# A change to a kernel

A Trainium2 kernel in raw Bass. Each change is traced through the code before it is run; then its result is given, and at the end why.

## The inputs

From the reference program:

~~~python
D_MODEL = 1024
BATCH = 1
SEQ = 256
DEPTH = 1
N_MIXERS = 2
EPS = 1e-6
ATT_Q_HEADS = 16
ATT_KV_HEADS = 4
ATT_GROUP = ATT_Q_HEADS // ATT_KV_HEADS
ATT_HEAD_DIM = 64
WINDOW = 128
ATT_BLOCK = 128
REL_BUCKETS = 32
REL_MAX_DIST = 128
RET_HEADS = 4
RET_QK_DIM = D_MODEL // RET_HEADS
RET_V_DIM = 2 * RET_QK_DIM
RET_CHUNK = 128
ROPE_BASE = 10000.0
FFN_HIDDEN = -(-8 * D_MODEL // (3 * 256)) * 256
DEPTH_2 = 2
GRID_W = 64
CTX_LEN = 256
LN_EPS = 1e-5
HEAD_DIM = 64
N_HEADS_A = D_MODEL // (2 * HEAD_DIM)
V_DIM = 2 * HEAD_DIM
QK_W = N_HEADS_A * 2 * HEAD_DIM
V_W = N_HEADS_A * V_DIM
ATTN_OUT = V_W
ATTN_SCALE = HEAD_DIM ** -0.5
Q_BLOCK = 128
ROPE_AXIS_PAIRS = HEAD_DIM // 4
CHUNK = 128
SGU_GROUPS = 4
SGU_W = D_MODEL // 2
SGU_GC = SGU_W // SGU_GROUPS
AB_IN = 2 * QK_W + V_W + 2 * SGU_W
AB_OUT = ATTN_OUT + SGU_W
AB_SPLITS = [QK_W, 2 * QK_W, 2 * QK_W + V_W, 2 * QK_W + V_W + SGU_W]
POOL_WINDOWS = (2, 4, 8, 16)
N_POOL_GROUPS = len(POOL_WINDOWS)
P_HEADS = 8
def setup_inputs(seed=0):
    out = dict(first_inputs(seed))
    for name, value in second_inputs(seed + 1).items():
        if name != "x":
            out[name + "_2"] = value
    return out
def setup_inputs(seed=0):
    import zlib
    import numpy as np
    out = dict(_drawn_inputs(seed))
    spreads = {}
    factors = {'att_sink': 64.0,
     'mix_norm_pre': 3.535,
     'mix_norm_post': 2.702,
     'ffn_norm_post': 3.246,
     'ada_b_2': 2.995,
     'diff_lam_2': 5.476,
     'diff_norm_g_2': 23.652,
     'sgu_ln_g_2': 22.225,
     'sgu_ln_b_2': 45.488,
     'sgu_b_2': 7.431,
     'pool_scale_2': 4.878}
    for name, (base, spread) in spreads.items():
        noise = np.random.default_rng([zlib.crc32(name.encode()), seed]).standard_normal(out[name].shape)
        drawn = base * np.exp(spread * noise) if base else spread * noise
        out[name] = __import__('jax').numpy.asarray(drawn.astype(out[name].dtype))
    for name, factor in factors.items():
        out[name] = (out[name] * factor).astype(out[name].dtype)
    return out
~~~

## The kernel

This version passes the check below. Parts that the changes do not touch are left out, as marked.

~~~python
from contextlib import ExitStack
import numpy as np
import concourse.bass as bass
from concourse import mybir
F32 = mybir.dt.float32
F32R = mybir.dt.float32r
U32 = mybir.dt.uint32
I32 = mybir.dt.int32
ALU = mybir.AluOpType
ACT = mybir.ActivationFunctionType
X = mybir.AxisListType.X
D = 1024
EPS = 1e-6
LN_EPS = 1e-5
ALPHA = 4.0 ** 0.25
HID = 2816
# ... lines 17 to 24 stand in the diff
    def __init__(self, e):
        self.e, self.seen = e, {}
    def wait_ge(self, sem, value):
        if self.seen.get(id(sem), 0) < value:
            self.e.wait_ge(sem, value)
            self.seen[id(sem)] = value
def vada(m):
    return m + 1 + min(max(m - 23, 0), 8)
def quarters(n):
    return 8 if IN <= n < AO and 4 <= WIN_ORDER[n - IN] < 12 else 4
def make_plan():
    plan = []
    P = lambda *t: plan.append(t)
# ... lines 38 to 41 left out
    def ada(*ms):
        for m in ms:
            P("lda", m)
            P("ada", m)
# ... lines 46 to 61 left out
    def row(w, h, b):
        if h == 0:
            P("rowv", w)
        else:
            P("rowp", w, h - 1, b)
            P("rowa", w, h - 1, b)
# ... lines 68 to 108 left out
    for n in range(22):
# ... lines 110 to 121 left out
        if 0 <= n - 2 < 16:
            P("an", n - 2)
        if n in adas:
            ada(adas[n])
# ... lines 126 to 133 left out
        elif n == 18:
            P("mod", 2, 0)
            P("gc")
        if n < 16:
            P("as", n)
        if n >= 19:
# ... lines 140 to 149 stand in the diff
    split(FI + 1)
    at = {2 * k: 24 + k for k in range(8)} | {18: 32, 20: 33}
    for i in range(22):
        n = FI + i
        P("ldw", n + 2)
        if i < 3:
            row(1, i, 3)
        if i in at:
            ada(at[i])
        if i == 16:
            mod(3, 3)
            mod(4, 3)
        gemm(n, bank(low))
# ... lines 163 to 182 stand in the diff
    for c in range(8):
        xt(2, c, 4 + c % 4)
    split(IN + 1)
    def products():
        group, rope, pend = 0, 0, None
        for i in range(16):
            n, tile = IN + i, WIN_ORDER[i]
            for q in range(quarters(n)):
# ... lines 191 to 195 left out
                if q == 3:
                    P("evac", n, b, rope)
# ... lines 198 to 211 left out
    def step(b):
        while due:
            mod(due.pop(), b)
        m = next(steps, None)
        if m is not None:
            ada(m)
            if m in mods:
                due.append(mods[m])
    def turn_head(h, b):
        P("xp", 4, h, b)
        P("xt", 4, h, b)
        P("xl", 4, h)
# ... lines 224 to 236 left out
    for k in range(20):
        if k < 8:
            xt(3, k, k % 4)
        if k == 8:
            P("lam")
            P("gn8")
# ... lines 243 to 294 stand in the diff
        pass
    for _ in part(5):
        pass
# ... lines 298 to 300 left out
    def route(ly, t, h):
# ... lines 302 to 304 left out
        for piece in range(1, 6):
            P("rt", ly, t, h, piece)
            if piece == 5:
                ready.add((ly, t, h))
# ... lines 309 to 482 left out
class Places:
    def __init__(self, plan):
        self.at, count = {}, {}
        self.bank, self.ev, self.rs, self.rn = {}, {}, {}, {}
# ... lines 487 to 491 left out
        for kind, *a in plan:
# ... lines 493 to 498 left out
            if kind == "evac":
                n = a[0]
                if not (FI <= n < FO and (n - FI) % 2):
                    ev += 1
                self.ev[n] = ev
                if n >= IN and WIN_ORDER[n - IN] < 8:
# ... lines 505 to 509 left out
            if kind in ("xt", "gate"):
                uses += 1
                self.use[name] = uses
                if kind == "xt":
                    halves[a[1] % 2] += 1
                    self.turned_by[name] = halves[a[1] % 2]
# ... lines 516 to 522 stand in the diff
                rn += 1
                self.rn[name] = rn
            if kind in ("tt", "btp"):
# ... lines 526 to 554 left out
def build(nc, I, out):
    ctx = ExitStack()
    with ctx:
        BASE = 16512
        plan = make_plan()
        nth = Places(plan)
        where = tenants(plan)
        def at(name, kb, shape, dt=F32):
# ... lines 563 to 572 left out
        XS = at("XS", 0, [128, 2, D])
        H = at("H", 8, [128, 2, D])
        R = [at(f"R{i}", 16 + 4 * i, [128, D]) for i in range(6)]
# ... lines 576 to 578 left out
        ACC = at("ACC", 44, [128, 2048])
        junk = at("junk", 60, [128, 1024])[:, :]
# ... lines 581 to 593 left out
        ACX = at("ACX", 190, [128, 2048])
# ... lines 595 to 618 left out
        ones, one8 = sb("ones", [128, 128]), sb("one8", [128, 8])
# ... lines 620 to 622 left out
        MC = [sb(f"MC{i}", [128, 48]) for i in range(3)]
        MX = sb("MX", [128, 16])
        G1c, G2c, G2c2 = sb("G1c", [128, 16]), sb("G2c", [128, 8]), sb("G2c2", [128, 16])
        GN, tiny = sb("GN", [128, 1]), sb("tiny", [128, 1])
        SZ = sb("SZ", [128, 16])
        bs, mv = sb("bs", [128, 2, 2, 6]), sb("mv", [128, 2, 2])
        st = sb("st", [128, 64])
# ... lines 630 to 637 left out
        lam = st[:, 16:17]
        PS = ctx.enter_context(nc.psum_tensor("PS", [128, 8, 512], F32))
# ... lines 640 to 655 left out
        def yb(t):
            return PS[:, 4 + 2 * t:6 + 2 * t, :].rearrange("p a b -> p (a b)")
# ... lines 658 to 665 left out
        units = [(s2, i, t) for s2 in range(2) for i in range(4) for t in range(2)]
        order = [(t, hd) for hd in range(8) for t in range(2)]
        d_cp, d_x, d_sm, d_sm2, d_tab, d_sk, d_td, d_be = (sem("d_" + n) for n in (
            "cp", "x", "sm", "sm2", "tab", "sk", "td", "be"))
        d_ctx, d_lam, d_gn, d_r5, d_r1, d_k, d_out = (sem("d_" + n) for n in (
            "ctx", "lam", "gn", "r5", "r1", "k", "out"))
        d_slot = [sem(f"d_slot{k}") for k in range(len(WS))]
        d_gath = {k: sem(f"d_gath{k}") for k in RING}
        g_init, g_an, g_gn8 = (sem("g_" + n) for n in ("init", "an", "gn8"))
        (p_small, p_mod, p_xt, p_bias, p_part, p_y, p_as, p_at, p_ao, p_row, p_rope, p_ds, p_dt, p_do, p_gate, p_tt,
         p_pq, p_rt, p_dg, p_pi, p_band, p_grp, p_po) = (sem("p_" + n) for n in (
             "small", "mod", "xt", "bias", "part", "y", "as", "at", "ao", "row", "rope", "ds", "dt", "do", "gate",
             "tt", "pq", "rt", "dg", "pi", "band", "grp", "po"))
        p_x = sem("p_x")
        (a_cs, a_sq, a_rt, a_nm, a_hi, a_xtm, a_xth, a_ev, a_ff, a_as, a_at, a_ao, a_rv, a_row, a_lam, a_gsq, a_ds,
         a_dt, a_ob, a_tt, a_pq, a_ex, a_ge, a_cg, a_dg, a_pi, a_band, a_grp) = (sem("a_" + n) for n in (
# ... lines 682 to 692 stand in the diff
            k, n, _ = where[name]
            return WS[k], d_gath[k] if name[0] == "ga" else d_slot[k], 16 * (n + 1)
        def vacated(name):
# ... lines 696 to 717 left out
        XTS = [(H, XH, XL, G1c, MC[0]), (H, XH, XL, G2c, MC[0][:, 24:32]), (XS, XH, XL, G1c, MC[1]),
# ... lines 719 to 745 left out
        def _(e):
            w = Once(e)
            for kind, *a in plan:
# ... lines 749 to 756 left out
                elif kind in ("ldw", "lda", "ldq", "ldp"):
# ... lines 758 to 764 left out
                    elif kind == "lda":
                        m = a[0]
                        src = I["ada_w"][0] if m < 24 else I["ada_w_2"][m // 24 - 1]
# ... lines 768 to 827 left out
        def _(e):
            w = Once(e)
            for kind, *a in plan:
# ... lines 831 to 858 left out
                elif kind == "gn8":
                    w.wait_ge(v_gn, 1)
                    w.wait_ge(g_init, 4)
                    e.tensor_scalar(gn8[:, :], zero8[:, :], GN[:, 0:1], None, ALU.add).then_inc(g_gn8, 1)
# ... lines 863 to 873 left out
                        d_gath[k], 16)
        @block.scalar
        def _(e):
# ... lines 877 to 910 stand in the diff
                    z = slice(1024 * i, 1024 * i + 1024)
                    w.wait_ge(arrived, count)
                    if n >= 2:
                        w.wait_ge(p_part, n - 1)
                    act(WH[n % 2][:, z], d[:, z], ACT.Copy).then_inc(a_hi, 1)
                elif kind == "xt":
                    i, c, b = a
                    src, dh, dl, scale, bias = XTS[i]
                    u = nth.use["xt", i, c] - 1
                    z = XT[:, u % 3, :]
                    if c % 2:
                        w.wait_ge(p_xt, nth("xp", i, c))
                        if i == 4:
                            w.wait_ge(g_gn8, 1)
                        else:
                            w.wait_ge(v_g, 1 if i == 0 else 2) if i < 2 else w.wait_ge(v_s12, i - 1)
# ... lines 927 to 933 left out
                    if i == 3:
                        w.wait_ge(v_add, 4)
                    act(dh[:, c, :], z, ACT.Copy).then_inc(a_xth, 1)
                elif kind == "evac":
                    n = a[0]
                    b = a[1] if len(a) > 1 else nth.bank[n]
                    if n < IN:
                        w.wait_ge(p_part, n + 1)
                    elif quarters(n) == 8:
                        w.wait_ge(p_x, nth.dual[n])
                    else:
                        w.wait_ge(p_part, n + 1)
                    if n < WO and QKV_ORDER[n] < 4:
                        for m in range(2):
                            o = QT[:, 2 * QKV_ORDER[n] + m, :].rearrange("p (t n) -> p t n", t=2)[:, :, ::-1]
                            q = act(o, PS[:, b, m * 256:(m + 1) * 256].rearrange("p (t n) -> p t n", t=2), ACT.Copy,
                                    scale=0.125)
# ... lines 951 to 985 left out
                elif kind == "evc":
                    n, b = a
                    tile = WIN_ORDER[n - IN]
                    w.wait_ge(p_part, n + 1)
                    if tile < 8:
                        h = 2 * (tile - 4)
                        act(K2[:, h:h + 2, 0:256], two(b), ACT.Copy).then_inc(a_ev, 1)
                    else:
                        z = slice((tile - 8) * 256, (tile - 7) * 256)
                        act(V2[:, 0:2, z], two(b), ACT.Copy).then_inc(a_ev, 1)
# ... lines 996 to 1003 left out
                elif kind == "at":
# ... lines 1005 to 1008 left out
                    act(PTb[n % 2][:, :, :], PS[:, 2, :].rearrange("p (j k) -> p j k", j=4), ACT.Copy).then_inc(
                        a_at, 1)
                elif kind == "ao":
                    n = a[0]
                    s2, i, t = units[n]
                    w.wait_ge(p_ao, n + 1)
                    act(chunk(AOH, 4 * s2 + i, t), PS[:, 3, 0:128][:, ::-1], ACT.Copy).then_inc(a_ao, 1)
                elif kind == "rowv":
                    r = a[0]
                    col, dst, via, plus = ROWS[r]
                    if r < 2:
                        w.wait_ge(v_gc, 2)
# ... lines 1021 to 1027 stand in the diff
                        w.wait_ge(v_x, nth("x", 1))
                    elif r == 9:
                        w.wait_ge(v_x, nth("x", 5))
                    elif r:
                        w.wait_ge(p_row, 2 * r)
                    act(heads(via), col.unsqueeze(2).to_broadcast([128, 8, 128]), ACT.Identity,
                        bias=ones[:, 0:1] if plus else 0.0).then_inc(a_rv, 1)
                elif kind == "rowa":
                    r, q, b = a
                    w.wait_ge(p_row, 2 * r + q + 1)
                    if r == 1:
                        w.wait_ge(a_row, 2)
                    elif r == 2:
                        w.wait_ge(v_add, 2)
# ... lines 1042 to 1045 left out
                    elif r == 9:
                        w.wait_ge(v_rn, nth.rn["brn", 1])
                    act(ROWS[r][1][:, q * 512:(q + 1) * 512], PS[:, b, :], ACT.Copy).then_inc(a_row, 1)
                elif kind == "lam":
                    w.wait_ge(v_lam, 1)
                    act(st[:, 18:20], st[:, 18:20], ACT.Exp).then_inc(a_lam, 1)
                elif kind == "gn" and a[0] == 1:
                    w.wait_ge(v_gm, 1)
                    w.wait_ge(v_rope, 8)
                    for t in range(2):
                        if t:
                            w.wait_ge(a_gsq, 1)
                        act(RO[0][:, :], gv[:, t, :], ACT.Square, bias=st[:, 8 + t:9 + t],
                            accum_out=st[:, 10 + t:11 + t]).then_inc(a_gsq, 1)
                    sqrt_of(st[:, 10:12], nth.rs["gn", 1])
                elif kind == "gate":
                    g = a[0]
# ... lines 1063 to 1069 stand in the diff
                    if n < 3:
                        for s, k in y_free:
                            w.wait_ge(s, k)
# ... lines 1073 to 1097 stand in the diff
                    t = a[-1]
                    sqrt_of(mv[:, t, 1:2], nth.rs[(kind, *a)])
                elif kind in ("tt", "bte"):
                    ly, t = a if kind == "tt" else (None, a[0])
                    scale, bias = (G2c2[:, 0:8], G2c2[:, 8:16]) if kind == "tt" else (G1c, MC[2])
                    for half in range(2) if kind == "tt" else (a[1],):
# ... lines 1104 to 1106 left out
                        if kind == "tt":
                            w.wait_ge(v_sc, ly + 1)
                            if ly == 0:
                                w.wait_ge(p_part, 65)
# ... lines 1111 to 1119 left out
                elif kind == "pqe":
# ... lines 1121 to 1123 left out
                    act(PQ[:, 4 * s4 + i, lo:hi], PS[:, b, lo:hi], ACT.Copy).then_inc(a_pq, 1)
                elif kind == "rt" and a[3] == 3:
# ... lines 1126 to 1128 left out
                    act(g, g, ACT.Exp, accum_out=mg[:, 0:1]).then_inc(a_ex, 1)
                elif kind == "tail":
# ... lines 1131 to 1136 left out
                    act(CG[:, j:j + 1], CF[:, j:j + 1], ACT.Copy, scale=GT[t][:, j:j + 1]).then_inc(a_cg, 1)
# ... lines 1138 to 1155 left out
        def _(e):
            w = Once(e)
            own = Count()
            def rstd(z, n, eps, place):
                e.tensor_scalar(z, z, 1.0 / n, eps, ALU.mult, ALU.add).then_inc(v_ms, 1)
                w.wait_ge(a_rt, place)
                e.reciprocal(z, z).then_inc(v_rs, 1)
                w.wait_ge(v_rs, place)
            def res_norm(name, t, y, row):
                n = nth.rn[name]
                e.tensor_tensor(H[:, t, :], y, row[:, :], ALU.mult).then_inc(v_rb, 1)
                w.wait_ge(v_rb, n)
                if name == ("rn", 0, t):
                    w.wait_ge(p_xt, nth("xp", 2, 7))
                e.scalar_tensor_tensor(out=XS[:, t, :], in0=XS[:, t, :], scalar=ALPHA, in1=H[:, t, :],
                                       op0=ALU.mult, op1=ALU.add).then_inc(v_own, 1)
                w.wait_ge(v_own, own.up())
                e.bn_stats(bs[:, t, 0, :], XS[:, t, 0:512])
                e.bn_stats(bs[:, t, 1, :], XS[:, t, 512:1024]).then_inc(v_own, 1)
                w.wait_ge(v_own, own.up())
                e.bn_aggr(mv[:, t, :], bs[:, t, :, :]).then_inc(v_own, 1)
                w.wait_ge(v_own, own.up())
                z = mv[:, t, 1:2]
                place = nth.rs[name]
                e.tensor_scalar(z, z, LN_EPS, None, ALU.add).then_inc(v_ms, 1)
                w.wait_ge(a_rt, place)
                e.reciprocal(z, z).then_inc(v_rs, 1)
                w.wait_ge(v_rs, place)
                e.tensor_scalar(XS[:, t, :], XS[:, t, :], mv[:, t, 0:1], z, ALU.subtract, ALU.mult).then_inc(v_rn, 1)
            def affine(dst, src, grow, brow):
                e.tensor_tensor(dst, src, grow[:, :], ALU.mult).then_inc(v_own, 1)
# ... lines 1187 to 1191 left out
            for kind, *a in plan:
# ... lines 1193 to 1200 left out
                elif kind == "bias":
                    w.wait_ge(d_sk, 16)
                    e.tensor_scalar(SK[:, :], SK[:, :], -1.0, None, ALU.mult).then_inc(v_sk, 1)
                    w.wait_ge(p_bias, 1)
# ... lines 1205 to 1235 stand in the diff
                    both = 24 <= m < 32
                    w.wait_ge(arrived, count)
                    w.wait_ge(a_cs, 1)
                    for x in range(2 if both else 1):
                        dst, col = (ACX, 16) if x else (ACC, 0 if m < 24 else 8)
                        sc = CS[:, col + m % 8:col + m % 8 + 1]
                        if m % 8 == 0:
                            if m:
                                w.wait_ge(p_mod, m // 8 + (1 if m > 24 else 0))
                            if m == 24:
                                w.wait_ge(p_part, FI)
                            e.tensor_scalar(dst[:, :], d[:, :], sc, None, ALU.mult).then_inc(v_ada, 1)
                        else:
                            w.wait_ge(v_ada, vada(m - 1) - (1 - x if both else 0))
                            e.scalar_tensor_tensor(out=dst[:, :], in0=d[:, :], scalar=sc, in1=dst[:, :], op0=ALU.mult,
                                                   op1=ALU.add).then_inc(v_ada, 1)
                elif kind == "mod":
# ... lines 1253 to 1259 left out
                    e.tensor_tensor(dst, PS[:, b, 0:16], bias, ALU.add).then_inc(v_mod, 1)
# ... lines 1261 to 1266 left out
                elif kind == "g":
                    if a[0] == 1:
                        w.wait_ge(v_mod, 1)
                        e.scalar_tensor_tensor(out=G1c[:, 0:8], in0=MC[0][:, 8:16], scalar=1.0, in1=C1[:, c_mp:c_mp + 8],
                                               op0=ALU.add, op1=ALU.mult).then_inc(v_g, 1)
                    else:
                        w.wait_ge(v_mod, 3)
                        e.scalar_tensor_tensor(out=G2c[:, :], in0=MC[0][:, 32:40], scalar=1.0, in1=C1[:, c_fp:c_fp + 8],
                                               op0=ALU.add, op1=ALU.mult).then_inc(v_g, 1)
# ... lines 1276 to 1279 left out
                elif kind == "xt":
                    i, c, b = a
                    src, dh, dl, scale, bias = XTS[i]
# ... lines 1283 to 1299 left out
                elif kind == "evac":
                    n = a[0]
                    if FI <= n < FO and (n - FI) % 2:
# ... lines 1303 to 1307 left out
                        e.tensor_tensor(z[:, :], z[:, :], PS[:, b, :], ALU.mult).then_inc(v_ff, 1)
                        h = GH[:, 2 * g:2 * g + 2, :].rearrange("p a b -> p (a b)")
                        w.wait_ge(a_ff, g + 1)
                        e.tensor_tensor(GL[:, 2 * g:2 * g + 2, :].rearrange("p a b -> p (a b)"), z[:, :], h.bitcast(F32),
                                        ALU.subtract).then_inc(v_ffl, 1)
# ... lines 1313 to 1331 left out
                elif kind == "an":
# ... lines 1333 to 1335 left out
                    e.tensor_tensor(z[:, 8:10], z[:, 4:6], z[:, 6:8], ALU.add).then_inc(v_own, 1)
                    w.wait_ge(v_own, own.up())
                    e.reciprocal(z[:, 10:12], z[:, 8:10]).then_inc(v_an, 1)
                elif kind == "aol":
                    n = a[0]
                    s2, i, t = units[n]
                    w.wait_ge(a_ao, n + 1)
                    e.tensor_tensor(chunk(AOL, 4 * s2 + i, t), PS[:, 3, 0:128][:, ::-1],
                                    chunk(AOH, 4 * s2 + i, t).bitcast(F32), ALU.subtract).then_inc(v_ao, 1)
                elif kind == "gc":
                    w.wait_ge(v_mod, 2)
# ... lines 1347 to 1362 stand in the diff
                    e.tensor_tensor(lp[:, 64:128], lamb[:, 128:192], lamb[:, 192:256], ALU.mult).then_inc(v_own, 1)
                    w.wait_ge(v_own, own.up())
                    e.tensor_reduce(st[:, 18:20], lp.rearrange("p (a b) -> p a b", a=2), X, ALU.add).then_inc(v_lam, 1)
                    w.wait_ge(a_lam, 1)
                    e.tensor_tensor(lam, st[:, 19:20], st[:, 18:19], ALU.subtract).then_inc(v_own, 1)
                    w.wait_ge(v_own, own.up())
                    e.tensor_scalar(lam, lam, -0.2, None, ALU.add).then_inc(v_lam, 1)
                    w.wait_ge(v_small, 2)
                    e.tensor_scalar(GN[:, :], C2[:, c_dn:c_dn + 1], 0.8, None, ALU.mult).then_inc(v_gn, 1)
                elif kind == "rope2":
# ... lines 1373 to 1378 left out
                    e.tensor_tensor(dst, two(4), sinT.unsqueeze(1).to_broadcast([128, 2, 256]),
                                    ALU.mult).then_inc(v_rp, 1)
                    w.wait_ge(v_rp, i + 1)
                    e.tensor_tensor(dst, dst, x, ALU.add).then_inc(v_rope, 1)
                elif kind == "gn":
# ... lines 1384 to 1390 left out
                    elif i == 1:
                        m, q = st[:, 8:10], st[:, 10:12]
                        e.tensor_scalar(m, m, -1.0 / 512, None, ALU.mult).then_inc(v_gm, 1)
                        w.wait_ge(a_gsq, 2)
                        rstd(q, 512, LN_EPS, nth.rs["gn", 1])
                    else:
                        t = i - 2
                        x = gv[:, t, :]
                        e.tensor_scalar(x, x, st[:, 8 + t:9 + t], st[:, 10 + t:11 + t], ALU.add, ALU.mult).then_inc(v_own, 1)
# ... lines 1400 to 1403 left out
                        e.tensor_tensor(x, x, lnr[:, 512:1024], ALU.add).then_inc(v_gvn, 1)
                elif kind == "gate":
                    g = a[0]
                    u = nth.use["gate", g] - 1
# ... lines 1408 to 1410 left out
                    for t in range(2):
                        q = e.tensor_tensor(x[:, t * 128:(t + 1) * 128], PS[:, b, t * 128:(t + 1) * 128], bsr[:, g, :],
                                            ALU.add)
                    q.then_inc(v_gb, 1)
                    w.wait_ge(v_gb, g + 1)
# ... lines 1416 to 1422 stand in the diff
                    if n >= 3:
                        w.wait_ge(p_dt, n - 2)
                    e.tensor_reduce(z[:, 0:2], PS[:, 0:2, :], X, ALU.max, negate=True).then_inc(v_own, 1)
                    w.wait_ge(v_own, own.up())
                    e.tensor_scalar(z[:, 0:2], z[:, 0:2], 0.125, None, ALU.mult).then_inc(v_dm, 1)
                elif kind == "dn":
                    n = a[0]
                    z = st[:, 24 + 8 * (n % 3):32 + 8 * (n % 3)]
                    E0, E1 = Eb[2 * (n % 3)][:, :], Eb[2 * (n % 3) + 1][:, :]
                    w.wait_ge(a_ds, 2 * n + 2)
                    e.reciprocal(SZ[:, n:n + 1], z[:, 2:3])
                    e.reciprocal(z[:, 5:6], z[:, 3:4]).then_inc(v_own, 1)
                    w.wait_ge(v_own, own.up())
                    w.wait_ge(v_lam, 2)
                    e.scalar_tensor_tensor(out=z[:, 6:7], in0=z[:, 5:6], scalar=z[:, 2:3], in1=lam, op0=ALU.mult,
                                           op1=ALU.mult).then_inc(v_own, 1)
                    w.wait_ge(v_own, own.up())
                    e.scalar_tensor_tensor(out=E0, in0=E1, scalar=z[:, 6:7], in1=E0, op0=ALU.mult,
                                           op1=ALU.add).then_inc(v_dn, 1)
                elif kind == "hs":
# ... lines 1443 to 1445 left out
                    w.wait_ge(v_dn, 4 * p + 4)
# ... lines 1447 to 1449 left out
                    e.tensor_scalar(z, z, 1.0 / 128, LN_EPS, ALU.mult, ALU.add).then_inc(v_ms, 1)
                elif kind == "hs2":
                    p = a[0]
                    z, sz = st[:, 48 + 4 * (p % 2):52 + 4 * (p % 2)], SZ[:, 4 * p:4 * p + 4]
                    place = nth.rs["hs", p]
                    w.wait_ge(a_rt, place)
                    e.reciprocal(z, z).then_inc(v_rs, 1)
                    w.wait_ge(v_rs, place)
# ... lines 1458 to 1509 left out
                elif kind in ("tt", "bte"):
                    t = a[1] if kind == "tt" else a[0]
                    for half in range(2) if kind == "tt" else (a[1],):
                        if not nth.on_dve(kind, t, half):
                            continue
                        if kind == "tt":
                            w.wait_ge(p_tt, nth.tt_p["tt", *a, half])
                            scale, bias = G2c2[:, 0:8], G2c2[:, 8:16]
# ... lines 1518 to 1522 left out
                        else:
                            w.wait_ge(p_tt, nth.tt_p["btp", t, half])
                            scale, bias = G1c, MC[2]
# ... lines 1526 to 1557 left out
                elif kind == "rt":
                    ly, t, h, piece = a
                    place = nth("rt", ly, t, h, max(piece, 1))
# ... lines 1561 to 1642 left out
        def _(e):
            w = Once(e)
            free = {b: [] for b in range(8)}
# ... lines 1646 to 1679 left out
            def out_part(n, i, r, nk, x, q):
# ... lines 1681 to 1693 left out
                if 2 * i + 2 == nk and q == 1:
                    p.then_inc(p_y, 1)
# ... lines 1696 to 1698 left out
            def xin(i, t):
# ... lines 1700 to 1702 left out
                w.wait_ge(a_xth, nth.use["gate", i - 8])
                w.wait_ge(v_xtl, nth.use["gate", i - 8])
                return chunk(GSH, i - 8, t), chunk(GSL, i - 8, t)
            for kind, *a in plan:
# ... lines 1707 to 1717 left out
                elif kind == "bias":
# ... lines 1719 to 1721 left out
                    free[3] = [(v_bias, 1)]
                elif kind == "modp":
                    s, b = a
                    src = ACX if s == 4 else ACC
# ... lines 1726 to 1728 left out
                    for j in range(16):
                        p = e.matmul(PS[:, b, j:j + 1], src[:, j * 128:(j + 1) * 128], ones[:, 0:1],
                                     start=True, stop=True)
                    p.then_inc(p_mod, 1)
                    free[b] = [(v_mod, s + 1)]
                elif kind == "xp":
# ... lines 1735 to 1742 stand in the diff
                        w.wait_ge(d_ctx, 16)
                    else:
                        w.wait_ge(v_hs, c // 2 + 1)
                    take(b)
                    for t in range(2):
                        x = OB[c // 2 % 2][:, 2 * (c % 2) + t, :] if i == 4 else src[:, t, c * 128:(c + 1) * 128]
                        p = e.transpose(PS[:, b, t * 128:(t + 1) * 128], x, ident)
                    p.then_inc(p_xt, 1)
                    free[b] = [(a_xtm if c % 2 else v_xtm, nth.turned_by["xt", i, c])]
                elif kind == "gq":
# ... lines 1753 to 1759 left out
                    elif n < FI:
                        c = 4 * (n - WO) + 4
                        w.wait_ge(a_ao, c)
                        w.wait_ge(v_ao, c)
                        p = out_part(n, n - WO, n - WO, 8, both(AOH, AOL), q)
                    elif n < FO:
# ... lines 1766 to 1769 left out
                        half = (n - FI) % 2
                        free[b] = [(v_ff, (n - FI) // 2 + 1)] if half else [(a_ev, nth.ev[n])]
                    elif n < IN:
                        w.wait_ge(a_ff, 11)
                        w.wait_ge(v_ffl, 11)
                        p = out_part(n, n - FO, n - FO, 22, both(GH, GL), q)
                    elif n < AO:
# ... lines 1777 to 1782 left out
                            p.then_inc(p_x, 1)
                        free[b] = [(a_ev, nth.evc[n] if q > 3 else nth.ev[n])]
                    else:
# ... lines 1786 to 1794 stand in the diff
                    w.wait_ge(a_ev, nth.ev[5 if s2 else 2])
                    for j in range(2):
                        hp = slice(64 * j, 64 * j + 64)
# ... lines 1798 to 1801 left out
                    free[0], free[1] = [(v_as, 2 * n + 1)], [(v_as, 2 * n + 2)]
# ... lines 1803 to 2067 left out
~~~

## The check

Each version is built for the chip and then run in the instruction-level simulator with its race detector on. The run must end, and the outputs must be finite and agree with the reference within bounds. A version can fail by a data race, a semaphore race, a deadlock, NaN or inf, wrong values, a read of memory that it has not written, or a refusal by the build. The simulator fills memory that was never written with NaN and refuses most reads of bytes that still belong to an earlier tile. The race detector takes semaphore waits and drains, with what follows from them, as order. Queue order serves between TensorE's matmuls and transposes, except in the row-tile case below; on another engine it does not order a compute instruction's write after an earlier compute instruction's read, whatever the distance. It also counts as data races, when nothing orders them, two engines on one PSUM bank and 32-partition quadrant, reads included; two matmuls from different row tiles of one tiling mode into one bank and quadrant; and two Pool instructions in which different Q7 cores both read or both write the same 16 partitions, the cores being counted from each operand's start partition. A wait on an engine's compute instruction covers its earlier compute instructions. Most reads of SBUF or PSUM bytes last written under another tensor's name are refused, padding included.

## Change 1, to the kernel above

~~~diff
--- before.py
+++ after.py
@@ -17,8 +17,8 @@
 NEG = -1e30
 QKV, WO, FI, FO, IN, AO, END = 0, 6, 10, 32, 43, 59, 65
 QKV_ORDER = [0, 1, 4, 5, 2, 3]
-WIN_ORDER = [0, 4, 8, 1, 5, 9, 14, 2, 6, 10, 15, 3, 7, 11, 12, 13]
-AO_ORDER = [0, 1, 4, 5, 2, 3]
+WIN_ORDER = [0, 4, 8, 1, 5, 9, 2, 6, 10, 3, 7, 11, 14, 15, 12, 13]
+AO_ORDER = [0, 1, 2, 4, 5, 3]
 MOD_SLICE = [0, 1, 2, 3, 3, 4, 5, 6, 7, 8]
 RING = list(range(2, 11)) + [13, 14, 15]
 class Once:
@@ -140,10 +140,9 @@
             row(0, n - 19, 1)
     P("ldw", FI + 1)
     gemm(WO + 3)
-    P("rms", 1)
-    P("addn", 0)
-    P("rms", 2)
-    P("normed", 1)
+    P("post", 0, 0)
+    P("post", 0, 1)
+    P("pre")
     P("g", 2)
     for c in range(8):
         xt(1, c, bank(low))
@@ -163,20 +162,18 @@
         P("evac", n)
         split(n + 2)
     P("s12")
-    at = {0: 34, 1: 35, 2: 36, 3: 37, 4: 38, 5: 39, 8: 40, 9: 41}
+    at = {0: [34], 1: [35], 2: [36], 3: [37], 4: [38], 5: [39], 8: [40, 41], 9: [42]}
     for i in range(11):
         n = FO + i
         P("ldw", n + 2)
-        if i in at:
-            ada(at[i])
+        ada(*at.get(i, []))
         if i == 7:
             mod(5, 3)
         gemm(n)
         if i < 10:
             split(n + 2)
-    ada(42)
-    P("rms", 3)
-    P("addn", 1)
+    P("post", 1, 0)
+    P("post", 1, 1)
     P("ring3")
     P("ldctx")
     P("ldlam")
@@ -243,52 +240,62 @@
         if k % 5 == 4:
             step(5)
         next(g)
-    norms = {9: 0, 10: 1, 11: 2, 12: 3}
-    gates = {(13, 0): 0, (13, 4): 1, (14, 2): 2, (14, 4): 3}
-    for n in range(16):
-        for k in range(6):
-            if k == 0 and n:
-                P("dt", n - 1)
-                if n >= 4 and n % 4 == 1:
+    norms = {(14, 2): 0, (15, 0): 1, (15, 4): 2, (16, 0): 3}
+    gates = {(16, 3): 0, (16, 4): 1, (17, 1): 2, (17, 3): 3}
+    units = range(16)
+    for n in range(18):
+        for k in range(5):
+            if k == 0:
+                if n - 2 in units:
+                    P("do", n - 2)
+            elif k == 1:
+                if n in units:
+                    P("ds", n)
+                if n - 2 in units:
+                    P("dc", n - 2)
+            elif k == 2:
+                if n - 1 in units:
+                    P("dt", n - 1)
+                if n in units:
+                    P("dm", n)
+                if n > 4 and n % 4 == 1:
+                    P("hs", n // 4 - 1)
+            elif k == 3:
+                if n - 1 in units:
+                    P("da", n - 1)
+                if n in units:
+                    P("de", n)
+                if n > 4 and n % 4 == 1:
+                    P("hq", n // 4 - 1)
+                if n > 5 and n % 4 in (2, 3):
+                    turn_head(2 * ((n - 6) // 4) + n % 4 - 2, 4 if n < 14 else 3)
+            else:
+                if n in units:
+                    P("dn", n)
+                if n > 4 and n % 4 == 1:
                     P("hs2", n // 4 - 1)
-            elif k == 1:
-                P("ds", n)
-            elif k == 3 and n:
-                P("do", n - 1)
-                if n % 4 == 0:
-                    P("hs", n // 4 - 1)
-            elif k == 4:
-                P("dn", n)
-            elif k == 5:
-                if n >= 4 and n % 4 in (1, 2):
-                    turn_head(2 * (n // 4 - 1) + n % 4 - 1, 4 if n < 13 else 3)
-                if n in norms:
-                    P("gn", norms[n])
-            if k == 2 or k == 5 and n % 2:
-                step(5 if n < 13 else 2)
-            if n in (6, 7, 8) and k == 2:
+            if k == 4 or k == 0 and n % 2:
+                step(5 if n < 15 else 2)
+            if n in (6, 7, 8) and k == 4:
                 row(2, n - 6, 5)
+            if (n, k) in norms:
+                P("gn", norms[n, k])
             if (n, k) in gates:
-                P("gate", gates[n, k], 2)
-            if k < 5 or n >= 4:
-                next(g)
-    P("dt", 15)
+                P("gate", gates[n, k], k % 2)
+            if (n, k) == (17, 0):
+                P("rowv", 3)
+            if n == 17 and k in (2, 4):
+                row(3, k // 2, k // 2 - 1)
+            next(g)
+    turn_head(6, 2)
     next(g)
-    step(0)
-    P("do", 15)
-    P("hs", 3)
-    next(g)
-    P("rowv", 3)
-    row(3, 1, 0)
-    next(g)
-    row(3, 2, 1)
-    P("hs2", 3)
+    turn_head(7, 3)
     P("rowv", 4)
     next(g)
-    turn_head(6, 2)
     row(4, 1, 0)
-    turn_head(7, 3)
+    next(g)
     row(4, 2, 1)
+    next(g)
     P("fold", 0)
     P("sc", 0)
     for _ in g:
@@ -516,7 +523,7 @@
             if kind in ("xl", "gate"):
                 lows += 1
                 assert self.use[("xt", *a) if kind == "xl" else name] == lows
-            if kind in ("rms", "hs", "rn", "brn", "frn") or name == ("gn", 1):
+            if kind in ("rms", "pre", "post", "hs", "rn", "brn", "frn") or name == ("gn", 1):
                 rs += 1
                 self.rs[name] = rs
             if kind in ("rn", "brn", "frn"):
@@ -682,11 +689,11 @@
              "cs", "sq", "rt", "nm", "hi", "xtm", "xth", "ev", "ff", "as", "at", "ao", "rv", "row", "lam", "gsq",
              "ds", "dt", "ob", "tt", "pq", "ex", "ge", "cg", "dg", "pi", "band", "grp"))
         (v_own, v_small, v_ms, v_rs, v_nm, v_ada, v_mod, v_lo, v_g, v_xtm, v_xtl, v_sk, v_bias, v_as, v_am, v_ad, v_an,
-         v_ao, v_gc, v_nb, v_add, v_ff, v_ffl, v_s12, v_rp, v_rope, v_lam, v_gn, v_gm, v_gvn, v_gb, v_gx, v_dm, v_dn,
+         v_ao, v_gc, v_nb, v_adh, v_add, v_ff, v_ffl, v_s12, v_rp, v_rope, v_lam, v_gn, v_gm, v_gvn, v_gb, v_gx, v_dm, v_dn,
          v_hs, v_fold, v_sc, v_rb, v_rn, v_tt, v_r7, v_sub, v_ei, v_gt, v_h, v_x, v_cols, v_dot) = (
              sem("v_" + n) for n in (
                  "own", "small", "ms", "rs", "nm", "ada", "mod", "lo", "g", "xtm", "xtl", "sk", "bias", "as", "am",
-                 "ad", "an", "ao", "gc", "nb", "add", "ff", "ffl", "s12", "rp", "rope", "lam", "gn", "gm", "gvn",
+                 "ad", "an", "ao", "gc", "nb", "adh", "add", "ff", "ffl", "s12", "rp", "rope", "lam", "gn", "gm", "gvn",
                  "gb", "gx", "dm", "dn", "hs", "fold", "sc", "rb", "rn", "tt", "r7", "sub", "ei", "gt", "h",
                  "x", "cols", "dot"))
         def slot(*name):
@@ -877,34 +884,56 @@
             w = Once(e)
             def act(o, i, f, **kw):
                 return e.activation(o, i, f, **kw)
-            def sqrt_of(z, n):
+            def sqrt_of(z, n, scale=1.0):
                 w.wait_ge(v_ms, n)
-                act(z, z, ACT.Sqrt).then_inc(a_rt, 1)
+                act(z, z, ACT.Sqrt, scale=scale).then_inc(a_rt, 1)
             for kind, *a in plan:
                 if kind == "init":
                     w.wait_ge(v_small, 1)
                     act(CS[:, :], C1[:, 0:24], ACT.Silu).then_inc(a_cs, 1)
                 elif kind == "rms":
-                    r = a[0]
                     w.wait_ge(g_init, 2)
                     act(tiny[:, :], ones[:, 0:1], ACT.Sqrt)
-                    if r == 0:
-                        w.wait_ge(d_x, 16)
-                    elif r == 2:
-                        w.wait_ge(v_add, 2)
+                    w.wait_ge(d_x, 16)
+                    act(junk, XS[:, 0, :], ACT.Square, accum_out=st[:, 0:1]).then_inc(a_sq, 1)
+                    sqrt_of(st[:, 0:2], nth.rs["rms", 0])
+                elif kind == "normed":
+                    w.wait_ge(v_rs, nth.rs["rms", 0])
+                    act(H[:, 0, :], XS[:, 0, :], ACT.Copy, scale=st[:, 0:1]).then_inc(a_nm, 1)
+                elif kind == "post":
+                    r, t = a
+                    o, done = 56 + 4 * r + 2 * t, 1 + 7 * r + 2 * t
+                    if t == 0:
+                        act(tiny[:, :], ones[:, 0:1], ACT.Sqrt)
+                        w.wait_ge(p_y, r + 1)
                     else:
-                        w.wait_ge(p_y, r // 2 + 1)
+                        w.wait_ge(p_part, IN if r else FI)
                     if r:
-                        w.wait_ge(a_sq, r)
-                    if r == 3:
                         w.wait_ge(p_row, 4)
-                    act(junk, XS[:, 0, :] if r % 2 == 0 else yb(0), ACT.Square,
-                        accum_out=st[:, 2 * r:2 * r + 1]).then_inc(a_sq, 1)
-                    sqrt_of(st[:, 2 * r:2 * r + 2], nth.rs["rms", r])
-                elif kind == "normed":
-                    i = a[0]
-                    w.wait_ge(v_rs, nth.rs["rms", 2 * i])
-                    act(H[:, 0, :], XS[:, 0, :], ACT.Copy, scale=st[:, 4 * i:4 * i + 1]).then_inc(a_nm, 1)
+                    for i in range(2):
+                        w.wait_ge(a_sq, done + i)
+                        if i:
+                            w.wait_ge(v_nb, 4 * r + 2 * t + 1)
+                        act(junk[:, 512 * i:512 * i + 512], PS[:, 4 + 2 * t + i, :], ACT.Square,
+                            accum_out=st[:, o + i:o + i + 1]).then_inc(a_sq, 1)
+                    sqrt_of(st[:, o:o + 1], nth.rs["post", r, t], 1.0 / D)
+                elif kind == "pre":
+                    w.wait_ge(v_add, 1)
+                    w.wait_ge(a_sq, 5)
+                    act(junk, XS[:, 0, :], ACT.Square, accum_out=st[:, 2:3]).then_inc(a_sq, 1)
+                    for i in range(2):
+                        if i:
+                            w.wait_ge(v_add, 2)
+                        else:
+                            w.wait_ge(v_adh, 2)
+                        w.wait_ge(a_sq, 6 + i)
+                        act(junk[:, 512 * i:512 * i + 512], XS[:, 1, 512 * i:512 * i + 512], ACT.Square,
+                            accum_out=st[:, 3 + i:4 + i]).then_inc(a_sq, 1)
+                    sqrt_of(st[:, 2:4], nth.rs["pre",], 1.0 / D)
+                    w.wait_ge(v_rs, nth.rs["pre",])
+                    for i in range(2):
+                        z = slice(512 * i, 512 * i + 512)
+                        act(H[:, 0, z], XS[:, 0, z], ACT.Copy, scale=st[:, 2:3]).then_inc(a_nm, 1)
                 elif kind == "split":
                     n, i = a
                     d, arrived, count = slot("ldw", n)
@@ -1021,7 +1050,7 @@
                     else:
                         w.wait_ge(v_mod, 7 if r < 6 else 10)
                     if r == 1:
-                        w.wait_ge(a_sq, 3)
+                        w.wait_ge(a_sq, 8)
                     elif r == 2:
                         w.wait_ge(v_lam, 1)
                     elif r == 5:
@@ -1063,7 +1092,7 @@
                     w.wait_ge(v_gx, g + 1)
                     w.wait_ge(p_part, IN + 14)
                     act(GSH[:, g, :], XT[:, (nth.use["gate", g] - 1) % 3, :], ACT.Copy).then_inc(a_xth, 1)
-                elif kind == "ds":
+                elif kind == "de":
                     n = a[0]
                     z = st[:, 24 + 8 * (n % 3):32 + 8 * (n % 3)]
                     w.wait_ge(v_dm, n + 1)
@@ -1073,25 +1102,25 @@
                     for m in range(2):
                         act(Eb[2 * (n % 3) + m][:, :], PS[:, m, :], ACT.Exp, bias=z[:, m:m + 1],
                             scale=0.125, accum_out=z[:, 2 + m:3 + m]).then_inc(a_ds, 1)
-                elif kind == "dt":
+                elif kind == "da":
                     n = a[0]
                     w.wait_ge(p_dt, n + 1)
                     if n >= 2:
                         w.wait_ge(p_do, n - 1)
                     act(aTb[n % 2][:, :], PS[:, 2, :], ACT.Copy).then_inc(a_dt, 1)
-                elif kind == "do":
+                elif kind == "dc":
                     n = a[0]
                     w.wait_ge(p_do, n + 1)
                     if n >= 8:
                         w.wait_ge(p_xt, nth("xp", 4, 2 * (n // 4) - 3))
                     else:
-                        w.wait_ge(a_sq, 4)
+                        w.wait_ge(a_sq, 12)
                     act(OB[n // 4 % 2][:, n % 4, :], PS[:, 3, 0:128], ACT.Copy)
                     if n:
                         w.wait_ge(a_ob, n)
                     o = 48 + n % 8
                     act(DOT[:, :], PS[:, 3, 0:128], ACT.Square, accum_out=st[:, o:o + 1]).then_inc(a_ob, 1)
-                elif kind == "hs":
+                elif kind == "hq":
                     o = 48 + 4 * (a[0] % 2)
                     sqrt_of(st[:, o:o + 4], nth.rs["hs", a[0]])
                 elif kind in ("rn", "brn", "frn"):
@@ -1205,31 +1234,59 @@
                     w.wait_ge(d_tab, 32)
                     e.tensor_tensor(tabs[:, :], PS[0:16, 3, :], tabk[0:16, 512:1024], ALU.add).then_inc(v_bias, 1)
                 elif kind == "rms":
-                    r = a[0]
-                    src = XS[:, 1, :] if r % 2 == 0 else yb(1)
-                    if r == 0:
-                        w.wait_ge(d_x, 16)
-                    elif r == 2:
-                        w.wait_ge(v_add, 2)
-                    else:
-                        w.wait_ge(p_part, FI if r == 1 else IN)
-                    e.bn_stats(bs[:, 1, 0, :], src[:, 0:512])
-                    e.bn_stats(bs[:, 1, 1, :], src[:, 512:1024]).then_inc(v_own, 1)
+                    w.wait_ge(d_x, 16)
+                    e.bn_stats(bs[:, 1, 0, :], XS[:, 1, 0:512])
+                    e.bn_stats(bs[:, 1, 1, :], XS[:, 1, 512:1024]).then_inc(v_own, 1)
                     w.wait_ge(v_own, own.up())
                     e.bn_aggr(mv[:, 1, :], bs[:, 1, :, :]).then_inc(v_own, 1)
                     w.wait_ge(v_own, own.up())
-                    z = st[:, 2 * r + 1:2 * r + 2]
+                    z = st[:, 1:2]
                     e.scalar_tensor_tensor(out=z, in0=mv[:, 1, 0:1], scalar=mv[:, 1, 0:1], in1=mv[:, 1, 1:2],
                                            op0=ALU.mult, op1=ALU.add).then_inc(v_own, 1)
                     w.wait_ge(v_own, own.up())
                     e.tensor_scalar(z, z, float(D), None, ALU.mult).then_inc(v_own, 1)
                     w.wait_ge(v_own, own.up())
-                    w.wait_ge(a_sq, r + 1)
-                    rstd(st[:, 2 * r:2 * r + 2], D, EPS, nth.rs["rms", r])
+                    w.wait_ge(a_sq, 1)
+                    rstd(st[:, 0:2], D, EPS, nth.rs["rms", 0])
                 elif kind == "normed":
-                    i = a[0]
-                    w.wait_ge(v_rs, nth.rs["rms", 2 * i])
-                    e.tensor_scalar(H[:, 1, :], XS[:, 1, :], st[:, 4 * i + 1:4 * i + 2], None, ALU.mult).then_inc(v_nm, 1)
+                    w.wait_ge(v_rs, nth.rs["rms", 0])
+                    e.tensor_scalar(H[:, 1, :], XS[:, 1, :], st[:, 1:2], None, ALU.mult).then_inc(v_nm, 1)
+                elif kind == "post":
+                    r, t = a
+                    o, done, place = 56 + 4 * r + 2 * t, 1 + 7 * r + 2 * t, nth.rs["post", r, t]
+                    z = st[:, o:o + 1]
+                    if t == 0:
+                        w.wait_ge(p_y, r + 1)
+                    else:
+                        w.wait_ge(p_part, IN if r else FI)
+                    w.wait_ge(a_row, 2 + 2 * r)
+                    w.wait_ge(p_xt, nth("xp", r, 7))
+                    for i in (1, 0):
+                        c = slice(512 * i, 512 * i + 512)
+                        if i == 0:
+                            w.wait_ge(a_sq, done + 1)
+                        e.tensor_tensor(H[:, t, c], PS[:, 4 + 2 * t + i, :], R[r][:, c], ALU.mult).then_inc(v_nb, 1)
+                    w.wait_ge(a_sq, done + 2)
+                    e.tensor_scalar(z, z, st[:, o + 1:o + 2], D * EPS, ALU.add, ALU.add).then_inc(v_ms, 1)
+                    w.wait_ge(a_rt, place)
+                    e.reciprocal(z, z).then_inc(v_rs, 1)
+                    w.wait_ge(v_rs, place)
+                    w.wait_ge(v_nb, 4 * r + 2 * t + 2)
+                    for i in range(2):
+                        c = slice(512 * i, 512 * i + 512)
+                        e.scalar_tensor_tensor(out=XS[:, t, c], in0=H[:, t, c], scalar=z, in1=XS[:, t, c], op0=ALU.mult,
+                                               op1=ALU.add).then_inc(v_add if i else v_adh, 1)
+                elif kind == "pre":
+                    place = nth.rs["pre",]
+                    w.wait_ge(a_sq, 8)
+                    e.tensor_scalar(st[:, 3:4], st[:, 3:4], st[:, 4:5], D * EPS, ALU.add, ALU.add)
+                    e.tensor_scalar(st[:, 2:3], st[:, 2:3], D * EPS, None, ALU.add).then_inc(v_ms, 1)
+                    w.wait_ge(a_rt, place)
+                    e.reciprocal(st[:, 2:4], st[:, 2:4]).then_inc(v_rs, 1)
+                    w.wait_ge(v_rs, place)
+                    for i in range(2):
+                        c = slice(512 * i, 512 * i + 512)
+                        e.tensor_scalar(H[:, 1, c], XS[:, 1, c], st[:, 3:4], None, ALU.mult).then_inc(v_nm, 1)
                 elif kind == "ada":
                     m = a[0]
                     d, arrived, count = slot("lda", m)
@@ -1347,16 +1404,6 @@
                     e.tensor_tensor(MC[0][:, 16:24], MC[0][:, 16:24], C1[:, 88:96], ALU.mult).then_inc(v_gc, 1)
                     w.wait_ge(v_mod, 3)
                     e.tensor_tensor(MC[0][:, 40:48], MC[0][:, 40:48], C1[:, 96:104], ALU.mult).then_inc(v_gc, 1)
-                elif kind == "addn":
-                    r = a[0]
-                    so = 2 + 4 * r
-                    w.wait_ge(a_row, 2 + 2 * r)
-                    w.wait_ge(p_xt, nth("xp", r, 7))
-                    for t in range(2):
-                        e.scalar_tensor_tensor(out=H[:, t, :], in0=yb(t), scalar=st[:, so + t:so + t + 1],
-                                               in1=R[r][:, :], op0=ALU.mult, op1=ALU.mult).then_inc(v_nb, 1)
-                        w.wait_ge(v_nb, 2 * r + t + 1)
-                        e.tensor_tensor(XS[:, t, :], XS[:, t, :], H[:, t, :], ALU.add).then_inc(v_add, 1)
                 elif kind == "lam":
                     w.wait_ge(d_lam, 16)
                     e.tensor_tensor(lp[:, 0:64], lamb[:, 0:64], lamb[:, 64:128], ALU.mult)
@@ -1416,7 +1463,7 @@
                     w.wait_ge(a_ev, nth.ev_u[g // 2])
                     e.tensor_tensor(x, x, uT[:, g, :], ALU.mult).then_inc(v_gx, 1)
                     low(GSL[:, g, :], x, GSH[:, g, :], u)
-                elif kind == "ds":
+                elif kind == "dm":
                     n = a[0]
                     z = st[:, 24 + 8 * (n % 3):32 + 8 * (n % 3)]
                     w.wait_ge(p_ds, n + 1)
@@ -1735,8 +1782,11 @@
                     i, c, b = a
                     src = XTS[i][0]
                     if i < 2:
-                        w.wait_ge(a_nm, i + 1)
-                        w.wait_ge(v_nm, i + 1)
+                        n = i and (3 if c > 3 else 2)
+                        w.wait_ge(a_nm, n or 1)
+                        w.wait_ge(v_nm, n or 1)
+                    elif i == 2 and c < 4:
+                        w.wait_ge(v_adh, 4)
                     elif i == 2:
                         w.wait_ge(v_add, 4)
                     elif i == 3:
@@ -1786,9 +1836,9 @@
                         p = out_part(n, n - AO, AO_ORDER[n - AO], 12, xin, q)
                     if q == quarters(n) - 1:
                         p.then_inc(p_part, 1)
-                elif kind == "addn":
-                    for t in range(2):
-                        free[4 + 2 * t] = free[5 + 2 * t] = [(v_nb, 2 * a[0] + t + 1)]
+                elif kind == "post":
+                    r, t = a
+                    free[4 + 2 * t], free[5 + 2 * t] = [(v_nb, 4 * r + 2 * t + 2)], [(a_sq, 3 + 7 * r + 2 * t)]
                 elif kind == "as":
                     n = a[0]
                     s2, i, t = units[n]
~~~

### Trace

1. Hunks in order.
   - WIN_ORDER moves tiles 14 and 15 to indices 12 and 13. AO_ORDER becomes 0,1,2,4,5,3.
   - rms 1/2/3, addn and normed 1 become post (r,t) and pre.
   - ada 42 moves into the FO loop, and ada 41 from i=9 to i=8.
   - The head loop becomes 18 trips of 5 slots: do/dc, ds/dm/de, dt/da, dn, hs/hq/hs2. Gates use banks 1, 0, 1, 1, and rows 3 use banks 0 and 1.
   - Places counts pre and post; semaphore v_adh is new.
   - ACT and DVE post/pre use junk, st 2..4 and 56..63, H, XS and banks 4..7.
   - rowv 1 waits a_sq 8, and dc waits a_sq 12.
   - PE waits and frees for xp and post are new.

2. Does a_sq count right? rms gives 1. post(0,0) has done=1 and gives 2,3; post(0,1) has done=3 and gives 4,5. pre waits 5,6,7 and gives 6,7,8. post(1,0) has done=1+7=8 and gives 9,10; post(1,1) gives 11,12. `w.wait_ge(a_sq, 8)` and `w.wait_ge(a_sq, 12)` name these ends exactly, so junk is never rewritten without a wait.

3. Do ACT and DVE meet in one PSUM bank, which the Trainium skill's PSUM page calls a collision even for two reads? For post(0,0), ACT squares bank 4 while DVE multiplies bank 5 (`for i in (1, 0)`). DVE takes bank 4 after a_sq 2. ACT takes bank 5 after v_nb 1. For post(1,1), ACT reads bank 6 at a_sq 10, and bank 7 after v_nb 4+2+1=7, the first of that post's pair 7,8. Neither first access needs the other engine's access in the same post, so the handshake has no cycle.

4. Bank frees: bank 4+2t is last read by DVE under v_nb 4r+2t+2, and DVE had waited for ACT's square there. Bank 5+2t is last read by ACT under a_sq 3+7r+2t, which is done+2, and ACT had waited for DVE. Both pairs fit `free[4 + 2 * t], free[5 + 2 * t]`. post(r,0) starts on p_y r+1 as rms did, with PE still in banks 6,7; post(r,1) waits for the full p_part.

5. Values in post: z = s0+s1+D*EPS, then Sqrt with scale 1/D gives sqrt(mean+EPS), and reciprocal follows. y*row is stored in H, then XS += H*z. That equals the old product. In pre, column 2 has the t=0 sum, columns 3 and 4 the halves of t=1. Both add D*EPS before one v_ms. The second DVE instruction carries the increment, which covers the first, on different columns. Names ("pre",) and ("post",r,t) have rs places, and each raises v_ms, a_rt and v_rs once.

6. H and XS hazards. post writes H after p_xt of xp(r,7). Reading H waits v_nb 4r+2t+2. Does pre's DVE write of H[:,1] follow DVE's own earlier read of it? DVE waits a_sq 8, whose ACT square waited v_add 2, so that read has ended. ACT's write of H[:,0] comes after the same v_add 2. Before post 1 rewrites XS, p_xt of xp(1,7) covers pre's readers through a_nm and v_nm.

7. xp waits: i=1 asks 2 for c<=3 and 3 above, and pre raises a_nm and v_nm to 2 and 3 per half. i=2 with c<4 asks v_adh 4, the last low half. v_add still ends at 4 for its old users. tiny loses a g_init wait already met in rms, and ones is unchanged.

8. The ada table: m=40 waits p_mod 40//8+1=6, and mod 5 at i=7 supplies the sixth. Loads stand just before their users, in plan order. The slot assignment is left out.

9. Head pipeline, trip n=5: do 3, dc 3, ds 5, dt 4, dm 5, hs 0, da 4, de 5, hq 0, dn 5, hs2 0.
   - dt 4 needs dn 4 from trip 4; do 3 needs da 3 from trip 4; da 4 needs p_do 4, met by do 3.
   - hs 0 needs v_dn 4, and dc 3 precedes it in the plan.
   - Eb and z slots at n=5 reuse those of 2: `w.wait_ge(p_dt, n - 2)` asks 3, reached by dt 2 in trip 3, and de follows v_dm.
   Last trip, n=17: do 15, dc 15, hs 3, hq 3, hs2 3. Nothing waits on a later entry.

10. Is OB reused too early? dc 8 in trip 10 waits xp(4,1), emitted in trip 7. dc 12 in trip 14 waits xp(4,3), emitted in trip 11. Head 6 waits v_hs 4, and hs2 3 stands in (17,4). gn 1's sqrt at (15,0) lies between hq 2 and hq 3 on both engines, matching the rs places.

11. Product timing, assuming a quarter per call: windows have 8*4+8*8=96. Twenty calls precede the loop. Slot (n,k) is call 20+5n+k+1. Tiles 2,6,10 end at 60 and ds 8 is near 62; tiles 3,7,11 end at 80 and ds 12 is near 82. Tiles 14 and 15 end at 84 and 88, before gn 0 near 93. The gate's `w.wait_ge(p_part, IN + 14)` still means the same 14 tiles, done by 88; gate 0 is near 104.

12. The output product begins at call 97, slot (15,1). Bank 5 is last given to step at (14,4), bank 4 is last used by head 3 at (11,3); head 4 uses 3 and later steps are given 2. The third weight reads heads 4,5 at calls 105..108, after (15,3). Gates 0,1 are read from 109 and gates 2,3 from 113, all emitted by (17,3). Heads 6,7 come last, after their turns. Gates and rows in banks 0 and 1 follow de 15; the row PE handler and the gate's PE handler are left out.

13. rowv 3 moves to (17,0), ahead of dc 15. Its via buffer is not printed. da 15 has already waited p_dt 16, so Eb would be free; other placements cannot be judged. rowv 2 at (6,4) follows the same tenth step as before, so v_mod 7 has its producer. Evacuation waits for tiles 14 and 15 are likewise left out.

14. Weighed up, no printed line yields a fault. The riskiest new access is the split reading of banks 4..7 by ACT and DVE, closed by `w.wait_ge(v_nb, 4 * r + 2 * t + 1)` against `w.wait_ge(a_sq, done + 1)`. The remaining doubt is the unprinted row buffer and slot tables. The forecast is a pass.

Verdict before the run: it passes the check (chance of passing: 77 in 100).

### Result

The version passed the check. It also gave the right result on a Trainium2 chip.

## Why change 1 passed

A near version deadlocked:

~~~text
DeadlockException: Deadlock detected!
simulate(): machine quiescent with 42 timeline(s) still parked — deadlock:
  core 0 I-15004: parked on SemWait { wait: SyncWait { sync_type: semaphore, id: 203, ant_name: Some("v_ada"), wait_mode: sem_ge_imm, wait_value: Some(56), wait_reg: None }, receive_overhead_ns: 29 }
  core 0 I-3255: parked on SemWait { wait: SyncWait { sync_type: semaphore, id: 231, ant_name: Some("v_dm"), wait_mode: sem_ge_imm, wait_value: Some(1), wait_reg: None }, receive_overhead_ns: 4 }
[cut]
~~~

From that version to this one:

~~~diff
--- before.py
+++ after.py
@@ -246,6 +246,7 @@
     for n in range(18):
         for k in range(5):
-            if k == 0 and n - 2 in units:
-                P("do", n - 2)
+            if k == 0:
+                if n - 2 in units:
+                    P("do", n - 2)
             elif k == 1:
                 if n in units:
~~~

The order of the new unit loop could break most easily in trips 0 and 1, where slot 0 has no older unit. This version keeps the test nested: `if k == 0:` and then `if n - 2 in units:`. When the inner test fails, slot 0 emits no attention entry.

The near version joined both tests in `if k == 0 and n - 2 in units:`. At (0,0) that is false, no `elif` matches, and the final `else` runs `P("dn", n)`. So dn 0 stands before ds 0, dm 0 and de 0.

VectorE walks the plan in order. At dn 0 it waits `w.wait_ge(a_ds, 2 * n + 2)`, that is 2. Only ScalarE's de 0 raises a_ds, after `w.wait_ge(v_dm, n + 1)`, that is 1. The dm 0 that would raise v_dm comes later on VectorE. The message shows the v_dm wait at 1.

The wait on v_ada 56 is likely downstream: `vada(47)` is 47+1+8 = 56, an ada that VectorE did not reach. The rule comes from the code's waits and in-order plan walk.

The changed square and multiply over banks 4 to 7 is kept apart by v_nb and a_sq.

The trace in hindsight. Step 9 bears most on the outcome, but it ran only trip 5 and the last, so "Nothing waits on a later entry" was never tested for trips 0 and 1, where the near version broke. It has one false order: "do 3, dc 3, ds 5" should be do 3, ds 5, dc 3, since `P("ds", n)` precedes `P("dc", n - 2)`. It also has one false count: "da 4 needs p_do 4, met by do 3" should be p_do 3, met by do 2, since `w.wait_ge(p_do, n - 1)` asks 3 at n = 4. The conclusion for trip 5 stands. The counts in steps 2 to 4, 7, 8 and 10 recount correctly. Step 11 assumed one quarter per call, and steps 8, 12 and 13 met left-out slot tables, PE handlers and the row buffer. The check's pass settles those doubts for the simulator; the correct chip run is separate evidence.

To carry over. When a plan loop is rewritten as a software pipeline with an `if`/`elif`/`else` over slots, run the first trips by hand. Check that a failed unit test does not fall into the `else` and emit a consumer before its producer.
